# Completion semaphores of the transposing DMAs in the second closing phase

A Trainium2 kernel in raw Bass, reviewed for correctness before it was run.

## The reference

~~~python
import jax, jax.numpy as jnp
from jax import lax
import numpy as np
D_MODEL = 2048
BATCH = 1
SEQ = 256
DEPTH = 2
PLE_DIM = 256
N_MIXERS = 2
RET_HEADS = 8
RET_QK_DIM = D_MODEL // RET_HEADS
RET_V_DIM = 2 * D_MODEL // RET_HEADS
RET_PROJ = 2 * RET_HEADS * RET_QK_DIM + 2 * RET_HEADS * RET_V_DIM
RET_CHUNK = 128
ROPE_BASE = 10000.0
POOL_WIDTH = 2 * D_MODEL
POOL_WINDOWS = (2, 4, 8, 16)
POOL_GROUPS = len(POOL_WINDOWS)
POOL_GROUP_DIM = POOL_WIDTH // POOL_GROUPS
N_RET_LAYERS = (DEPTH + 1) // 2
N_POOL_LAYERS = DEPTH // 2
NORM_EPS = 1e-6
GN_EPS = 1e-5
kernel_name = "retnet_pool_interleaved_hybrid"
def rms_norm(x, gain):
    x32 = x.astype(jnp.float32)
    y = x32 * lax.rsqrt(jnp.mean(x32 * x32, axis=-1, keepdims=True) + NORM_EPS)
    return (y * gain.astype(jnp.float32)).astype(x.dtype)
def rotate_pairs(x, cos, sin):
    xr = x.reshape(x.shape[:-1] + (x.shape[-1] // 2, 2))
    x0, x1 = xr[..., 0], xr[..., 1]
    out = jnp.stack([x0 * cos - x1 * sin, x1 * cos + x0 * sin], axis=-1)
    return out.reshape(x.shape)
def retention_branch(xn, w_in, w_out):
    b, s, _ = xn.shape
    h, dk, dv, c = RET_HEADS, RET_QK_DIM, RET_V_DIM, RET_CHUNK
    n = s // c
    f32 = jnp.float32
    q, k, v, g = jnp.split(xn @ w_in, [h * dk, 2 * h * dk, 2 * h * dk + h * dv], axis=-1)
    q = q.reshape(b, s, h, dk).astype(f32)
    k = k.reshape(b, s, h, dk).astype(f32)
    v = v.reshape(b, s, h, dv).astype(f32)
    pos = jnp.arange(s, dtype=f32)
    freq = ROPE_BASE ** (-jnp.linspace(0.0, 1.0, dk // 2, dtype=f32))
    ang = pos[:, None] * freq[None, :]
    cos = jnp.cos(ang)[None, :, None, :]
    sin = jnp.sin(ang)[None, :, None, :]
    q = rotate_pairs(q, cos, sin)
    k = rotate_pairs(k, cos, sin) * (dk ** -0.5)
    log_gamma = jnp.log1p(-(2.0 ** (-5.0 - jnp.arange(h, dtype=f32))))
    idx = jnp.arange(c, dtype=f32)
    diff = idx[:, None] - idx[None, :]
    inner_decay = jnp.where(diff[None] >= 0,
                            jnp.exp(jnp.maximum(diff, 0.0)[None] * log_gamma[:, None, None]),
                            0.0)
    q_decay = jnp.exp((idx + 1.0)[:, None] * log_gamma[None, :])
    k_decay = jnp.exp((c - 1.0 - idx)[:, None] * log_gamma[None, :])
    chunk_decay = jnp.exp(c * log_gamma)
    qc = q.reshape(b, n, c, h, dk)
    kc = k.reshape(b, n, c, h, dk)
    vc = v.reshape(b, n, c, h, dv)
    scores = jnp.einsum('bnihd,bnjhd->bnhij', qc, kc) * inner_decay
    y_inner = jnp.einsum('bnhij,bnjhv->bnihv', scores, vc)
    def step(state, inp):
        q_n, k_n, v_n = inp
        y = jnp.einsum('bihd,bhdv->bihv', q_n, state) * q_decay[None, :, :, None]
        state = state * chunk_decay[None, :, None, None] + jnp.einsum(
            'bjhd,bjhv->bhdv', k_n * k_decay[None, :, :, None], v_n)
        return state, y
    state0 = jnp.zeros((b, h, dk, dv), f32)
    _, y_cross = lax.scan(step, state0, (jnp.moveaxis(qc, 1, 0), jnp.moveaxis(kc, 1, 0),
                                         jnp.moveaxis(vc, 1, 0)))
    y = (y_inner + jnp.moveaxis(y_cross, 0, 1)).reshape(b, s, h, dv)
    mu = jnp.mean(y, axis=-1, keepdims=True)
    var = jnp.mean(jnp.square(y - mu), axis=-1, keepdims=True)
    y = ((y - mu) * lax.rsqrt(var + GN_EPS)).reshape(b, s, h * dv).astype(xn.dtype)
    return (jax.nn.silu(g) * y) @ w_out
def pool_branch(xn, w_in, w_group, scale, w_out):
    b, s, _ = xn.shape
    u, g = jnp.split(xn @ w_in, 2, axis=-1)
    u32 = u.astype(jnp.float32)
    csum = jnp.cumsum(u32, axis=1)
    t = jnp.arange(s)
    outs = []
    for gi, w in enumerate(POOL_WINDOWS):
        lo, hi = gi * POOL_GROUP_DIM, (gi + 1) * POOL_GROUP_DIM
        c_g = csum[..., lo:hi]
        c_lag = jnp.pad(c_g, ((0, 0), (w, 0), (0, 0)))[:, :s]
        cnt = jnp.minimum(t + 1, w).astype(jnp.float32)[None, :, None]
        outs.append((c_g - c_lag) / cnt - u32[..., lo:hi])
    d = jnp.stack(outs, axis=2).astype(xn.dtype)
    mixed = jnp.einsum('bsgc,gce->bsge', d, w_group).reshape(b, s, POOL_WIDTH) * scale
    return (mixed * jax.nn.silu(g)) @ w_out
def setup_inputs(seed: int = 0) -> dict:
    key = jax.random.key(seed)
    ks = jax.random.split(key, 16)
    nrm = jax.random.normal
    f32 = jnp.float32
    x = nrm(ks[0], (BATCH, SEQ, D_MODEL), f32)
    p = nrm(ks[1], (DEPTH, BATCH, SEQ, PLE_DIM), f32)
    ret_norm = 1.0 + 0.02 * nrm(ks[2], (N_RET_LAYERS, D_MODEL), f32)
    ret_w_in = nrm(ks[3], (N_RET_LAYERS, D_MODEL, RET_PROJ), f32) * D_MODEL ** -0.5
    ret_w_out = nrm(ks[4], (N_RET_LAYERS, RET_HEADS * RET_V_DIM, D_MODEL), f32) * (RET_HEADS * RET_V_DIM) ** -0.5
    pool_norm = 1.0 + 0.02 * nrm(ks[5], (N_POOL_LAYERS, D_MODEL), f32)
    pool_w_in = nrm(ks[6], (N_POOL_LAYERS, D_MODEL, 2 * POOL_WIDTH), f32) * D_MODEL ** -0.5
    pool_w_group = nrm(ks[7], (N_POOL_LAYERS, POOL_GROUPS, POOL_GROUP_DIM, POOL_GROUP_DIM), f32) * POOL_GROUP_DIM ** -0.5
    pool_scale = 1.0 + 0.1 * nrm(ks[8], (N_POOL_LAYERS, POOL_WIDTH), f32)
    pool_w_out = nrm(ks[9], (N_POOL_LAYERS, POOL_WIDTH, D_MODEL), f32) * POOL_WIDTH ** -0.5
    ple_norm = 1.0 + 0.02 * nrm(ks[10], (DEPTH, D_MODEL), f32)
    ple_w_gate = nrm(ks[11], (DEPTH, D_MODEL, D_MODEL), f32) * D_MODEL ** -0.5
    ple_w_proj = nrm(ks[12], (DEPTH, PLE_DIM, D_MODEL), f32) * PLE_DIM ** -0.5
    final_norm = 1.0 + 0.02 * nrm(ks[13], (D_MODEL,), f32)
    return {"x": x, "p": p, "ret_norm": ret_norm, "ret_w_in": ret_w_in, "ret_w_out": ret_w_out,
            "pool_norm": pool_norm, "pool_w_in": pool_w_in, "pool_w_group": pool_w_group,
            "pool_scale": pool_scale, "pool_w_out": pool_w_out, "ple_norm": ple_norm,
            "ple_w_gate": ple_w_gate, "ple_w_proj": ple_w_proj, "final_norm": final_norm}
def reference(x, p, ret_norm, ret_w_in, ret_w_out, pool_norm, pool_w_in, pool_w_group,
              pool_scale, pool_w_out, ple_norm, ple_w_gate, ple_w_proj, final_norm):
    h = x
    for i in range(DEPTH):
        j = i // N_MIXERS
        if i % N_MIXERS == 0:
            h = h + retention_branch(rms_norm(h, ret_norm[j]), ret_w_in[j], ret_w_out[j])
        else:
            h = h + pool_branch(rms_norm(h, pool_norm[j]), pool_w_in[j], pool_w_group[j],
                                pool_scale[j], pool_w_out[j])
        gate = jax.nn.sigmoid(rms_norm(h, ple_norm[i]) @ ple_w_gate[i])
        h = h + gate * (p[i] @ ple_w_proj[i])
    return rms_norm(h, final_norm)
_drawn_inputs = setup_inputs
def setup_inputs(seed=0):
    import zlib
    import numpy as np
    out = dict(_drawn_inputs(seed))
    spreads = {}
    factors = {'ret_norm': 2.847, 'pool_norm': 5.36, 'ple_norm': 50.847, 'final_norm': 7.686}
    for name, (base, spread) in spreads.items():
        noise = np.random.default_rng([zlib.crc32(name.encode()), seed]).standard_normal(out[name].shape)
        drawn = base * np.exp(spread * noise) if base else spread * noise
        out[name] = __import__('jax').numpy.asarray(drawn.astype(out[name].dtype))
    for name, factor in factors.items():
        out[name] = (out[name] * factor).astype(out[name].dtype)
    return out
~~~

## The kernel before

This version failed with a semaphore race:

~~~text
SemaphoreRace: Activation (I-5648) waits for semaphore $145 halvesT_landed >= 1024, which can be met by SP (I-687) (incremented it to 1008), SP (I-688) (incremented it to 1024) and also by SP (I-695) (incremented it to 1040), SP (I-696) (incremented it to 1056): on hardware the wait may pass after either.
~~~

Parts that the change does not touch are left out, as marked.

~~~python
from contextlib import ExitStack
import concourse.bass as bass
from concourse import mybir
F32 = mybir.dt.float32
F32R = mybir.dt.float32r
I32 = mybir.dt.int32
U16 = mybir.dt.uint16
ALU = mybir.AluOpType
ACT = mybir.ActivationFunctionType
AX = mybir.AxisListType
P = 128
D = 2048
TT = 2
SEQ = TT * P
COL = 512
NC = D // COL
KD = D // P
HEADS = 8
DK = D // HEADS
WINDOWS = (2, 4, 8, 16)
GROUPS = len(WINDOWS)
GDIM = 2 * D // GROUPS
KG = GDIM // P
KP = 2
NORM_EPS = 1e-6
GN_EPS = 1e-5
UNIT = 2
PIECE = 4
RING = 4
RAW = 4
KD_U = KD // UNIT
RO_U = COL // P // UNIT
PO_U = KG // UNIT
HEAD_U = 3 * KD_U + NC * RO_U
GROUP_U = 4 * KD_U + 2 * PO_U + NC * PO_U
EMB_U = NC
GATE_U = NC * KD_U
RET0 = 0
RET1 = 3 * KD_U
CLOSE_A = RET1 + (HEADS - 1) * HEAD_U
POOL0 = CLOSE_A + EMB_U + NC * RO_U + GATE_U
POOL1 = POOL0 + 4 * KD_U + 2 * PO_U
CLOSE_B = POOL1 + (GROUPS - 1) * GROUP_U
UNITS = CLOSE_B + EMB_U + NC * PO_U + GATE_U
PIECES = UNITS * UNIT // PIECE
STAGES = 5
MAGIC = 0x5F3759DF
NEWTON = 3
LAST = ((0, 0, COL, "C"), (1, 0, COL, "C"))
RS_STEPS = 3 + 3 * NEWTON
HEAD_STEPS = 3 + RS_STEPS
O_RET = (HEADS - 2) * NC
WARM = 18
PAD = WINDOWS[-1] // 2
WINDOW_STEPS = 5
U_FIRST = (KD_U + 3, 2 * KD_U + 3)
U_LATER = (2 * KD_U - 2, 3 * KD_U - 2)
LANDING = 7
TURNS = 2 * (HEADS - 1)
Z0 = EMB_U + NC * RO_U
Z1 = EMB_U + NC * PO_U
H_TURNS = (tuple((2, c, Z0 + KD_U * (c + 1) + 6, Z0 + KD_U * (c + 1) + (13 if c < 2 else 11)) for c in range(NC - 1)),
           tuple((3, c, EMB_U + PO_U * (c + 1) + 3, join) for c, join in enumerate((Z1 - 3, Z1 + 1, Z1 + 4))))
BY_PE = [(1, c) for c in range(NC)] + [(2, c) for c in range(NC - 1, NC)] + [(3, c) for c in range(NC - 1, NC)]
POOL_TURNS = TURNS + len(H_TURNS[0])
CLOSE_TURNS = POOL_TURNS + 4 * GROUPS - 2
LATE = 3
LAST_X = 6
FIRST = [(p, k) for k in range(4) for p in "AC"] + [("A", k) for k in range(4, KD_U)] + [("C", k) for k in range(4, KD_U)]
FIRST_X = {FIRST.index(("A", k)): k for k in range(1, KD_U)}
# ... lines 71 to 78 left out
def trunk(nc, stream, first0, first1, x, xT, pT, gains, pool_scale, final_gain, rope, decay, wider, counts, ident, out):
    with ExitStack() as ctx:
        def sb(name, shape, dt):
            return ctx.enter_context(nc.sbuf_tensor(name, shape, dt))
        def sem(name):
            return ctx.enter_context(nc.semaphore(name))
# ... lines 85 to 98 left out
        LINE = 512
# ... lines 100 to 124 left out
        ARENA_KB = 48
# ... lines 126 to 163 left out
        half_oT = KG // 2 * SEQ * 4
        in_close = (turn_buffers("_r", oT0 + half_oT, oT0 + KG * SEQ * 4 + half_oT, arena0 + 32 * 1024),
                    [turn_buffers(f"_p{i}", halves_at, halvesT_at, sig0) for i, (halves_at, halvesT_at) in enumerate(
                        ((arena0 + 40 * 1024, arena0 + 44 * 1024), (pT_hi0, pT_lo0)))])
        acc = {n: [ctx.enter_context(nc.psum_tensor(f"acc{n}{t}", [P, COL], F32)) for t in range(TT)] for n in "ABC"}
        side = [ctx.enter_context(nc.psum_tensor(f"side{b}", [P, COL], F32)) for b in range(2)]
        w_landed = [sem(f"w_landed{s}") for s in range(RAW)]
        first_landed = [sem(f"first_landed{b}") for b in range(UNIT)]
        xT_landed = [sem(f"xT_landed{c}") for c in range(NC)]
        first_hi = sem("first_hi")
        first_lo = sem("first_lo")
        x0_hi = sem("x0_hi")
        x0_ready = sem("x0_ready")
        zero_ready = sem("zero_ready")
        gain_landed = sem("gain_landed")
        x_landed = [sem(f"x_landed{c}") for c in range(NC)]
        p_landed = sem("p_landed")
        rope_landed = sem("rope_landed")
        dec_landed = sem("dec_landed")
        idn_landed = sem("idn_landed")
        pscale_landed = sem("pscale_landed")
        inv_landed = sem("inv_landed")
        fgain_landed = sem("fgain_landed")
        stored = sem("stored")
        hi_ready = sem("hi_ready")
        lo_ready = sem("lo_ready")
        unit_used = sem("unit_used")
        p_hi = sem("p_hi")
        p_split = sem("p_split")
        hT_done = sem("hT_done")
        hT_hi = sem("hT_hi")
        xT_ready = sem("xT_ready")
        ssq_ready = sem("ssq_ready")
        rs_ready = sem("rs_ready")
        qk_read = sem("qk_read")
        qk_ready = sem("qk_ready")
        qkT_done = sem("qkT_done")
        qkT_hi_ready = sem("qkT_hi_ready")
        qkT_ready = sem("qkT_ready")
        st_done = sem("st_done")
        halves_ready = sem("halves_ready")
        halvesT_landed = sem("halvesT_landed")
        words_ready = sem("words_ready")
        turn_begun = sem("turn_begun")
        pr_whole = sem("pr_whole")
        pr_hi_ready = sem("pr_hi_ready")
        pr_ready = sem("pr_ready")
        v_hi_ready = sem("v_hi_ready")
        v_ready = sem("v_ready")
        y_done = sem("y_done")
        sig_ready = sem("sig_ready")
        g_read = sem("g_read")
        y_gated = sem("y_gated")
        yT_done = sem("yT_done")
        yT_hi = sem("yT_hi")
        yT_ready = sem("yT_ready")
        o_read = sem("o_read")
        e_read = sem("e_read")
        z_read = sem("z_read")
        h_ready = sem("h_ready")
        u_ready = sem("u_ready")
        d_scaled = sem("d_scaled")
        d_hi_ready = sem("d_hi_ready")
        d_ready = sem("d_ready")
        psig_ready = sem("psig_ready")
        pg_ready = sem("pg_ready")
        m_ready = sem("m_ready")
        mT_done = sem("mT_done")
        mT_hi = sem("mT_hi")
        mT_ready = sem("mT_ready")
        fin_ready = sem("fin_ready")
        out_v = sem("out_v")
        out_a = sem("out_a")
        tile_done = sem("tile_done")
        z_tile = sem("z_tile")
        ssq_tile = sem("ssq_tile")
        rs_tile = sem("rs_tile")
        fin_tile = sem("fin_tile")
        h_tile = sem("h_tile")
        dve_step = sem("dve_step")
        block = ctx.enter_context(nc.Block())
        @block.sync
        def _(sp):
            def x_chunk(c):
                sp.dma_start(h[:, :, c * COL:(c + 1) * COL],
                             x[:, c * COL:(c + 1) * COL].rearrange("(t p) d -> p t d", p=P)).then_inc(x_landed[c], 16)
            def piece(s):
                sp.dma_start(w_raw[:, s, :], stream[s, :, :]).then_inc(w_landed[s], 16)
            sp.dma_start(first[:, 0:KD + SEQ + COL], first0).then_inc(first_landed[0], 16)
            sp.dma_start(w_raw[:, 0, UNIT * COL:], stream[0, :, UNIT * COL:]).then_inc(w_landed[0], 16)
            def xT_part(c):
                cols = x_cols(4 * c, 4 * c + 4)
                sp.dma_start(xT_raw[:, cols], xT[:, cols]).then_inc(xT_landed[c], 16)
            rounds = stream.rearrange("(i s) p n -> i s p n", s=RAW)
            def next_round(i, s):
                sp.wait_ge(lo_ready, i * (2 * RAW) + (2 * s + 2 - 2 * RAW))
                sp.dma_start(w_raw[:, s, :], rounds[i, s, :, :]).then_inc(w_landed[s], 16)
            piece(1)
            xT_part(1)
            x_chunk(0)
            piece(2)
            x_chunk(1)
            piece(3)
            xT_part(2)
            x_chunk(2)
            next_round(1, 0)
            x_chunk(3)
            xT_part(3)
            next_round(1, 1)
            sp.dma_start(ropec[:], rope[0]).then_inc(rope_landed, 16)
            sp.dma_start(ropes[:], rope[1]).then_inc(rope_landed, 16)
            next_round(1, 2)
            next_round(1, 3)
            def transpose_halves(bufs):
                for t in range(TT):
                    sp.dma_start_transpose(bufs[1][:, :, t * P:(t + 1) * P],
                                           bufs[0][:, t, :, :].rearrange("p two n -> p (two n)")).then_inc(halvesT_landed, 16)
            def pieces(u0, u1, loop, n, turns, bufs):
                for q in range(u0 // 2, u1 // 2):
                    for j, u in enumerate(turns):
                        if u == 2 * q - u0:
                            sp.wait_ge(halves_ready, n + (2 * j + 2))
                            sp.sem_inc(turn_begun, 1)
                            transpose_halves(bufs[j])
                    next_round(loop + q // RAW, q % RAW)
            pieces(2 * 2 * RAW, RET1, 0, 0, (), ())
            with sp.Fori(1, HEADS) as hd:
                pieces(RET1, RET1 + HEAD_U, (hd - 1) * (HEAD_U // (2 * RAW)), hd * 4 - 4, (12, 20), [in_emb] * 2)
            pieces(CLOSE_A, POOL0, 0, 2 * TURNS, [H_TURNS[0][c][2] + 8 for c in range(2)], [in_close[0]] * 2)
            pieces(POOL0, POOL1, 0, 2 * TURNS + 4, (H_TURNS[0][2][2] + 8 - (POOL0 - CLOSE_A), 20, 28), [in_close[0], in_emb, in_emb])
            with sp.Fori(1, GROUPS) as g:
                pieces(POOL1, POOL1 + GROUP_U, (g - 1) * (GROUP_U // (2 * RAW)), g * 8 + (2 * POOL_TURNS - 4), (10, 16, 22, 30),
                       [in_emb] * 4)
            pieces(CLOSE_B, UNITS, 0, 2 * CLOSE_TURNS, [at_u + 9 for _stage, _c, at_u, _join in H_TURNS[1]], [in_close[1][c % 2] for c in range(3)])
            sp.wait_ge(out_v, 2)
            sp.wait_ge(out_a, 2)
            sp.dma_start(out[0:P, :], emb[:, 0, :]).then_inc(stored, 16)
            sp.wait_ge(out_v, 3)
            sp.wait_ge(out_a, 3)
            sp.dma_start(out[P:, 0:2 * COL], emb[:, 1, 0:2 * COL]).then_inc(stored, 16)
            sp.wait_ge(out_v, 4)
            sp.dma_start(out[P:, 3 * COL:], emb[:, 1, 3 * COL:]).then_inc(stored, 16)
            sp.wait_ge(stored, 4 * 16)
        @block.gpsimd
        def _(pool):
            pool.wait_ge(xT_landed[NC - 1], 16)
            pool.dma_start(idn[:], ident).then_inc(idn_landed, 16)
            pool.dma_start(gain[:], gains).then_inc(gain_landed, 16)
            pool.dma_start(pscale[:], pool_scale).then_inc(pscale_landed, 16)
            pool.wait_ge(rope_landed, 32)
            pool.dma_start(dec[:], decay).then_inc(dec_landed, 16)
            pool.dma_start(p_raw, pT).then_inc(p_landed, 16)
            pool.wait_ge(yT_done, 1)
            pool.dma_start(wide[:], wider).then_inc(inv_landed, 16)
            pool.dma_start(inv[:], counts).then_inc(inv_landed, 16)
            pool.wait_ge(d_ready, 2 * GROUPS)
            pool.dma_start(fgain[:], final_gain).then_inc(fgain_landed, 16)
        @block.tensor
        def _(pe):
            def products(t, s, pair, hi, lo, k0, first, last, a=0, n=COL):
                for b in range(UNIT):
                    xh = hi[:, k0 + b, t * P:(t + 1) * P]
                    xl = lo[:, k0 + b, t * P:(t + 1) * P]
                    wh = w_hi[:, s, b * COL + a:b * COL + a + n]
                    wl = w_lo[:, s, b * COL + a:b * COL + a + n]
                    pe.matmul(acc[pair][t][:, 0:n], xh, wh, start=first and b == 0, stop=False)
                    pe.matmul(acc[pair][t][:, 0:n], xh, wl, start=False, stop=False)
                    mm = pe.matmul(acc[pair][t][:, 0:n], xl, wh, start=False, stop=last and b == UNIT - 1)
                return mm
            def unit(u, base, pair, hi, lo, k0, first, last, seg=0):
                pe.wait_ge(lo_ready, base + (u + 1))
                for t in range(TT):
                    mm = products(t, (seg + u) % RING, pair, hi, lo, k0, first, last)
                mm.then_inc(unit_used, 1)
            def transpose4(src, tiles):
                for j in range(4):
                    for t in range(TT):
                        mm = pe.transpose(side[j // 2][:, (j % 2) * SEQ + t * P:(j % 2) * SEQ + (t + 1) * P],
                                          src(t)[:, tiles + j * P:tiles + (j + 1) * P], idn[:])
                return mm
            def h_transposes(stage, c):
                pe.wait_ge(h_ready, NC * (stage - 1) + c + 1)
                i = BY_PE.index((stage, c))
                if i:
                    pe.wait_ge(xT_ready, NC * (BY_PE[i - 1][0] - 1) + BY_PE[i - 1][1] + 1)
                transpose4(lambda t: h[:, t, :], c * COL).then_inc(hT_done, 1)
            def y_transposes(hd):
                pe.wait_ge(y_gated, hd + 1)
                transpose4(lambda t: yn[:, t, :], 0).then_inc(yT_done, 1)
            def qk_transposes(hd):
                pe.wait_ge(qk_ready, hd + 1)
                transpose4(lambda t: qk[:, t, :], 0).then_inc(qkT_done, 1)
            def scores(hd):
                pe.wait_ge(qkT_ready, hd + 1)
                for keys, queries, o in ((slice(0, P), slice(0, SEQ), 0), (slice(P, SEQ), slice(P, SEQ), SEQ)):
                    for j in range(2):
                        st = side[0][:, o:o + queries.stop - queries.start]
                        kh, kl = qkT_hi[:, 2 + j, keys], qkT_lo[:, 2 + j, keys]
                        qh, ql = qkT_hi[:, j, queries], qkT_lo[:, j, queries]
                        pe.matmul(st, kh, qh, start=j == 0, stop=False)
                        pe.matmul(st, kh, ql, start=False, stop=False)
                        mm = pe.matmul(st, kl, qh, start=False, stop=j == 1)
                mm.then_inc(st_done, 1)
            def values(hd):
                pe.wait_ge(pr_ready, hd + 1)
                pe.wait_ge(v_ready, hd + 1)
                for b, cols, t, a, e in ((0, slice(0, P), 0, True, True), (1, slice(P, SEQ), 0, True, False),
                                         (1, slice(SEQ, SEQ + P), 1, False, True)):
                    pe.matmul(side[b][:], pr_hi[:, cols], v_hi[:, t, :], start=a, stop=False)
                    pe.matmul(side[b][:], pr_hi[:, cols], v_lo[:, t, :], start=False, stop=False)
                    mm = pe.matmul(side[b][:], pr_lo[:, cols], v_hi[:, t, :], start=False, stop=e)
                mm.then_inc(y_done, 1)
            def first_units():
                for u in range(2):
                    for b in range(UNIT):
# ... lines 379 to 382 left out
                        for t in range(TT):
                            pe.matmul(acc["AC"[u]][t][:], xa_hi[:, b, t * P:(t + 1) * P], wh, start=b == 0, stop=False)
                        pe.wait_ge(x0_ready, b + 1)
                        for t in range(TT):
                            pe.matmul(acc["AC"[u]][t][:], xa_lo[:, b, t * P:(t + 1) * P], wh, start=False, stop=False)
                        pe.wait_ge((first_lo, lo_ready)[b], u + 1)
                        for t in range(TT):
                            mm = pe.matmul(acc["AC"[u]][t][:], xa_hi[:, b, t * P:(t + 1) * P], wl, start=False, stop=False)
                    mm.then_inc(unit_used, 1)
            def first_head():
# ... lines 393 to 539 left out
            pe.wait_ge(zero_ready, 1)
            for _i in range(WARM):
                pe.matmul(side[0][:], junk[:, 0, 0:P], junk[:, 0, :], start=True, stop=True)
            first_head()
            with pe.Fori(1, HEADS) as hd:
                head(hd, hd * HEAD_U + (RET1 - HEAD_U))
            close(0, CLOSE_A, CLOSE_A % RING, RO_U)
            group(0, POOL0, True, POOL0 % RING)
            with pe.Fori(1, GROUPS) as g:
                group(g, g * GROUP_U + (POOL1 - GROUP_U), False, POOL1 % RING)
            close(1, CLOSE_B, CLOSE_B % RING, PO_U)
            for i, (t, a, n, pair) in enumerate(LAST):
                for k in range(KD_U - RING, KD_U):
                    if i == 0:
                        pe.wait_ge(lo_ready, UNITS - KD_U + k + 1)
                    mm = products(t, (UNITS - KD_U + k) % RING, pair, xb_hi, xb_lo, k * UNIT, False, k == KD_U - 1, a, n)
                mm.then_inc(tile_done, 1)
        @block.scalar
        def _(act):
            def split_hi(u, base, seg, landings):
                r = (seg + u) % (2 * RAW)
                if u % 2 == 0:
                    act.wait_ge(w_landed[r // 2], landings(u))
                if not (isinstance(base, int) and base + u < RING):
                    act.wait_ge(unit_used, base + (u + 1 - RING))
                act.copy(w_hi[:, r % RING, :], w_raw[:, r // 2, (r % 2) * 1024:(r % 2 + 1) * 1024]).then_inc(hi_ready, 1)
            def landed(base):
                return lambda u: ((base + u) // (2 * RAW) + 1) * 16
            def squares(stage, c):
                if stage * NC + c:
                    act.wait_ge(ssq_ready, stage * NC + c)
                if stage == 0:
                    act.wait_ge(x_landed[c], 16)
                for t in range(TT):
                    sq = act.activation(junk[:, t, :], h[:, t, c * COL:(c + 1) * COL],
                                        ACT.Square, accum_out=ssq[:, stage, t, c:c + 1])
                sq.then_inc(ssq_ready, 1)
            def stream_hi(stage, c):
                hi = xb_hi if stage % 2 else xa_hi
                if (stage, c) in BY_PE:
                    act.wait_ge(hT_done, BY_PE.index((stage, c)) + 1)
                for j in range(4):
                    k = 4 * c + j
                    src = side[j // 2][:, (j % 2) * SEQ:(j % 2 + 1) * SEQ]
                    if (stage, c) not in BY_PE:
                        src = (in_close[0] if stage == 2 else in_close[1][0])[2][:, j, :]
                    cp = act.activation(hi[:, k, :], src, ACT.Copy, scale=gain[:, stage, k:k + 1])
                    if j % 2:
                        cp.then_inc(hT_hi, 1)
            def x0_hi_part(k):
                act.wait_ge(xT_landed[k // 4], 16)
                if k == UNIT:
                    act.wait_ge(x0_ready, UNIT)
                act.activation(xa_hi[:, k, :], xT_raw[:, x_cols(k, k + 1)], ACT.Copy, scale=gain0[:, k:k + 1]).then_inc(x0_hi, 1)
            def first_units_hi():
                for u in range(2):
                    for b in range(UNIT):
                        if u == 0:
                            act.wait_ge(first_landed[b], 16)
                        if u == 1 and b == 0:
                            act.wait_ge(w_landed[0], 16)
                        i = u * UNIT + b
                        act.copy(w_hi[:, u, b * COL:(b + 1) * COL], w_first[b] if u == 0 else w_raw[:, 0, i * COL:(i + 1) * COL]
                                 ).then_inc((first_hi, hi_ready)[b], 1)
            def v_hi_part(hd, done):
                act.wait_ge(unit_used, done)
                for t in range(TT):
                    act.activation(v_hi[:, t, :], acc["C"][t][:], ACT.Copy, scale=rs[:, 0, t:t + 1]).then_inc(v_hi_ready, 1)
            def pr_hi_part(hd):
                act.wait_ge(pr_whole, hd + 1)
                act.copy(pr_hi[:], pr[:]).then_inc(pr_hi_ready, 1)
            def halves_of(src, bufs):
                for t in range(TT):
                    act.copy(bufs[0][:, t, :, :], src[:, t, :].bitcast(U16).rearrange("p (n two) -> p two n", two=2)
                             ).then_inc(halves_ready, 1)
            def words_of(n, bufs, dst):
                act.wait_ge(halvesT_landed, n * (16 * TT) + 16 * TT)
                for i in range(2):
                    act.copy(dst[:].bitcast(U16).rearrange("p k (n two) -> p two k n", two=2)[:, i, :, :],
                             bufs[1][:, 4 * i:4 * i + 4, :]).then_inc(words_ready, 1)
            def h_halves(stage, c):
                act.wait_ge(h_ready, NC * (stage - 1) + c + 1)
                halves_of(h[:, :, c * COL:(c + 1) * COL], in_close[0] if stage == 2 else in_close[1][c % 2])
            def h_words(stage, c, turn):
                bufs = in_close[0] if stage == 2 else in_close[1][c % 2]
                if stage > 1 and c:
                    act.wait_ge(xT_ready, NC * (stage - 1) + c)
                words_of(turn, bufs, bufs[2])
                act.wait_ge(words_ready, turn * 2 + 2)
                stream_hi(stage, c)
            def qk_halves(hd):
                act.wait_ge(qk_ready, hd + 1)
                halves_of(qk, in_emb)
            def qk_words(hd):
                act.wait_ge(yT_ready, hd)
                words_of(hd * 2 - 1, in_emb, words)
                act.wait_ge(words_ready, hd * 4)
                for b in range(2):
                    act.copy(qkT_hi[:, 2 * b:2 * b + 2, :], words[:, 2 * b:2 * b + 2, :]).then_inc(qkT_hi_ready, 1)
            def y_halves(hd):
                act.wait_ge(y_gated, hd + 1)
                halves_of(yn, in_emb)
            def y_words(hd):
                act.wait_ge(qkT_ready, hd + 1)
                words_of(hd * 2, in_emb, words)
                act.wait_ge(words_ready, hd * 4 + 2)
                for b in range(2):
                    act.copy(oT_hi[:, 2 * b:2 * b + 2, :], words[:, 2 * b:2 * b + 2, :]).then_inc(yT_hi, 1)
            def qkT_hi_part(hd):
                act.wait_ge(qkT_done, hd + 1)
                for b in range(2):
                    act.copy(qkT_hi[:, 2 * b:2 * b + 2, :], side[b][:].rearrange("p (k n) -> p k n", n=SEQ)
                             ).then_inc(qkT_hi_ready, 1)
            def g_sigmoid(hd, done):
                act.wait_ge(unit_used, done)
                for t in range(TT):
                    act.activation(sig[:, t, :], acc["B"][t][:], ACT.Sigmoid, scale=rs[:, 0, t:t + 1]).then_inc(sig_ready, 1)
            def y_hi_part(hd):
                act.wait_ge(yT_done, 1)
                for b in range(2):
                    act.copy(oT_hi[:, 2 * b:2 * b + 2, :], side[b][:].rearrange("p (k n) -> p k n", n=SEQ)
                             ).then_inc(yT_hi, 1)
            def emb_out(layer, c, base):
                act.wait_ge(unit_used, base + c + 1)
                for t in range(TT):
                    cp = act.copy(emb[:, t, c * COL:(c + 1) * COL], acc["AC"[c % 2]][t][:])
                cp.then_inc(e_read, 1)
            def z_sigmoid(layer, c, done):
                act.wait_ge(unit_used, done)
                for t in range(TT):
                    sg = act.activation(sig[:, t, :], acc["ACBC"[c]][t][:], ACT.Sigmoid,
                                        scale=rs[:, 2 * layer + 1, t:t + 1])
                sg.then_inc(z_read, 1)
            def finished(n, stage):
                act.wait_ge(h_ready, n + 1)
                squares(stage, n % NC)
            def u_part(n, pair, done):
                act.wait_ge(unit_used, done)
                for t in range(TT):
                    cp = act.activation(u[:, t, :], acc[pair][t][:], ACT.Copy, scale=rs[:, 2, t:t + 1])
                cp.then_inc(u_ready, 1)
            def u_halves(n):
                act.wait_ge(u_ready, n + 1)
                halves_of(u, in_emb)
            def uT_part(n, turn):
                if not (isinstance(n, int) and n == 0):
                    act.wait_ge(d_scaled, n)
                words_of(turn, in_emb, uT)
            def m_halves(n, c):
                act.wait_ge(m_ready, n + 1)
                halves_of(gm[:, c, :, :], in_emb)
            def m_words(n, k0, c, turn):
                if c:
                    act.wait_ge(mT_ready, n)
                words_of(turn, in_emb, words)
                act.wait_ge(words_ready, turn * 2 + 2)
                for j in range(4):
                    cp = act.activation(oT_hi[:, 4 * c + j, :], words[:, j, :], ACT.Copy, scale=pscale[:, bass.ds(k0 + j, 1)])
                    if j % 2:
                        cp.then_inc(mT_hi, 1)
            def d_hi_part(n, c):
                act.wait_ge(d_scaled, n + 1)
                for b in range(2):
# ... lines 703 to 748 left out
            def group(g, base, first, seg, landings):
                o = 0 if first else NC * PO_U
                n2 = g * 2
                turn = POOL_TURNS if first else POOL_TURNS - 2 + g * 4
                turns = U_FIRST if first else U_LATER
                for u in range(4 * KD_U + 2 * PO_U + o):
# ... lines 755 to 765 left out
                    if not first and u == KD_U - 2:
                        m_words(n2 - 2, g * KG - KG, 0, turn)
                        m_halves(n2 - 1, 1)
                    if not first and u == 2 * KD_U - 3:
                        m_words(n2 - 1, g * KG - KG // 2, 1, turn + 1)
                    if u == KD_U + 2:
                        if first:
# ... lines 773 to 776 left out
                    for i, at_u in enumerate(turns):
                        if u == at_u:
                            u_halves(n2 + i)
                        if u == at_u + LANDING:
                            uT_part(n2 + i, turn + (i if first else i + 2))
                        if u == at_u + LANDING + WINDOW_STEPS + 1:
                            d_hi_part(n2 + i, i)
                    if u == 3 * KD_U + o + 2:
                        pg_sigmoid(n2, "A", base + (3 * KD_U + o), first)
                    if u == 4 * KD_U + o + 2:
                        pg_sigmoid(n2 + 1, "C", base + (4 * KD_U + o), False)
            def close(layer, base, ou):
                seg = base % (2 * RAW)
# ... lines 790 to 831 left out
            with act.Fori(1, HEADS) as hd:
                head(hd, hd * HEAD_U + (RET1 - HEAD_U), False,
                     lambda u: hd * (HEAD_U // 8 * 16) + ((RET1 - HEAD_U + u) // 8 + 1) * 16)
            act.wait_ge(gain_landed, 16)
# ... lines 836 to 838 left out
            with act.Fori(1, GROUPS) as g:
                group(g, g * GROUP_U + (POOL1 - GROUP_U), False, POOL1 % 8,
                      lambda u: g * (GROUP_U // 8 * 16) + ((POOL1 - GROUP_U + u) // 8 + 1) * 16)
            close(1, CLOSE_B, PO_U)
# ... lines 843 to 869 left out
        def _(dve):
            own = Steps(dve, dve_step)
            def split_lo(u, base, seg):
                r = (seg + u) % (2 * RAW)
                dve.wait_ge(hi_ready, base + (u + 1))
                dve.tensor_tensor(w_lo[:, r % RING, :], w_raw[:, r // 2, (r % 2) * 1024:(r % 2 + 1) * 1024],
                                  w_hi[:, r % RING, :].bitcast(F32), ALU.subtract).then_inc(lo_ready, 1)
            def rsqrt(dst, src, scale, eps):
                w = dst.shape[-1]
                nx, nt, ni = (a[:, 0:w] for a in (nx2, nt2, ni2))
                own.mark(dve.tensor_scalar(nx, src, scale, eps, ALU.mult, ALU.add))
                own.wait()
                own.mark(dve.tensor_scalar(ni, nx.bitcast(I32), 1, None, ALU.logical_shift_right))
                own.wait()
                own.mark(dve.tensor_scalar(dst.bitcast(I32), ni, -1, MAGIC, ALU.mult, ALU.add))
                own.wait()
                for i in range(NEWTON):
                    own.mark(dve.scalar_tensor_tensor(out=nt, in0=dst, scalar=-0.5, in1=nx, op0=ALU.mult, op1=ALU.mult))
                    own.wait()
                    own.mark(dve.tensor_tensor(nt, nt, dst, ALU.mult))
                    own.wait()
                    ins = dve.scalar_tensor_tensor(out=dst, in0=nt, scalar=1.5, in1=dst, op0=ALU.add, op1=ALU.mult)
                    if i < NEWTON - 1:
                        own.mark(ins)
# ... lines 894 to 901 left out
            def stream_lo(stage, c):
                hi, lo = (xb_hi, xb_lo) if stage % 2 else (xa_hi, xa_lo)
                for j in range(4):
# ... lines 905 to 908 left out
                    if (stage, c) not in BY_PE:
                        src = (in_close[0] if stage == 2 else in_close[1][0])[2][:, j, :]
                    ins = dve.scalar_tensor_tensor(
                        out=lo[:, k, :], in0=src,
# ... lines 913 to 932 left out
            def rotate(hd, done):
                dve.wait_ge(unit_used, done)
                for t in range(TT):
                    heads = acc["A"][t][:].rearrange("p (two d) -> p two d", d=DK)
                    dve.scalar_tensor_tensor(out=qk[:, t, :].rearrange("p (two d) -> p two d", d=DK), in0=heads,
                                             scalar=rs[:, 0, t:t + 1],
                                             in1=ropec[:, t, :].unsqueeze(1).to_broadcast([P, 2, DK]),
                                             op0=ALU.mult, op1=ALU.mult)
                    swapped = acc["A"][t][:].rearrange("p (h i two) -> p h i two", two=2, i=DK // 2)[:, :, :, ::-1]
                    ins = dve.scalar_tensor_tensor(
                        out=qk2[:, t, :].rearrange("p (h i two) -> p h i two", two=2, i=DK // 2), in0=swapped,
                        scalar=rs[:, 0, t:t + 1],
                        in1=ropes[:, t, :].rearrange("p (i two) -> p i two", two=2).unsqueeze(1)
                        .to_broadcast([P, 2, DK // 2, 2]),
                        op0=ALU.mult, op1=ALU.mult)
# ... lines 948 to 1004 left out
            def add_gated(n):
# ... lines 1006 to 1009 left out
                dve.tensor_tensor(h[:, :, c * COL:(c + 1) * COL], h[:, :, c * COL:(c + 1) * COL], sig[:], ALU.add
                                  ).then_inc(h_ready, 1)
            def window_step(g, n, i, turn):
                a, b = sums[(i + 1) % 2], sums[i % 2]
                core = slice(PAD, PAD + SEQ)
                if i == 0:
                    dve.wait_ge(words_ready, turn * 2 + 2)
                    if not (isinstance(n, int) and n == 0):
                        dve.wait_ge(d_ready, n)
# ... lines 1019 to 1046 left out
            def mix(n, c, pair, done):
# ... lines 1048 to 1050 left out
                ins.then_inc(m_ready, 1)
            def m_lo_part(n, k0, c, last=False):
                for j in range(4):
                    if j % 2 == 0:
# ... lines 1055 to 1061 left out
            def head(hd, base, first):
# ... lines 1063 to 1065 left out
                for u in range(2 if first else 0, 3 * KD_U + o):
# ... lines 1067 to 1077 left out
                    if not first and u == KD_U + 3:
                        y_lo_part(hd - 1, False)
                    if u == (KD_U + 2 if not first else 14):
                        if first:
# ... lines 1082 to 1102 left out
            def group(g, base, first, seg):
                o = 0 if first else NC * PO_U
                n2 = g * 2
                turn = POOL_TURNS if first else POOL_TURNS - 2 + g * 4
                turns = U_FIRST if first else U_LATER
                for u in range(4 * KD_U + 2 * PO_U + o):
# ... lines 1109 to 1132 left out
                    for i, at_u in enumerate(turns):
# ... lines 1134 to 1136 left out
                        if 0 <= step <= WINDOW_STEPS:
                            window_step(g, n2 + i, step, turn + (i if first else i + 2))
                        if step == WINDOW_STEPS + 1:
                            d_lo_part(n2 + i, i)
# ... lines 1141 to 1197 left out
            with dve.Fori(1, HEADS) as hd:
                own.base = hd * HEAD_STEPS + (start - HEAD_STEPS)
                head(hd, hd * HEAD_U + (RET1 - HEAD_U), False)
            assert own.n == HEAD_STEPS, own.n
            own.base, own.n = 0, start + (HEADS - 1) * HEAD_STEPS
# ... lines 1203 to 1208 left out
            with dve.Fori(1, GROUPS) as g:
                own.base = g * steps + (start - steps)
                group(g, g * GROUP_U + (POOL1 - GROUP_U), False, POOL1 % 8)
            assert own.n == steps, own.n
            own.base, own.n = 0, start + (GROUPS - 1) * steps
# ... lines 1214 to 1267 left out
def _tables():
# ... lines 1269 to 1282 left out
    return {
        "rope": rope.astype(f), "decay": decay.astype(f), "wider": np.tile(wider.reshape(1, -1), (P, 1)).astype(f),
        "counts": np.broadcast_to(inv[None], (P, GROUPS, SEQ)).astype(f), "ident": np.eye(P, dtype=f),
    }
def _stream(ret_in, ret_out, pool_in, pool_group, pool_out, gate_w, proj_w):
# ... lines 1288 to 1302 left out
    DV = 2 * DK
# ... lines 1304 to 1328 left out
def kernel(x, p, ret_norm, ret_w_in, ret_w_out, pool_norm, pool_w_in, pool_w_group, pool_scale, pool_w_out,
# ... lines 1330 to 1352 left out
    }
    nc = bacc.Bacc("TRN2", target_bir_lowering=False, num_devices=1)
    arrays = {f"in_{k}_dram": np.ascontiguousarray(v) for k, v in arrays.items()}
    args = {k[3:-5]: nc.dram_tensor(k, v.shape, F32, kind="ExternalInput").ap() for k, v in arrays.items()}
    out = nc.dram_tensor("out_dram", (SEQ, D), F32, kind="ExternalOutput").ap()
# ... lines 1358 to 1361 left out
~~~

## The change

In the second closing phase the first three column chunks of h are split into 16-bit halves, transposed by DMA and joined into words again, through two alternating buffer sets. Two of these turns can now be in flight at once, so their landings must be told apart. The change gives the turn in the second buffer set its own semaphore, `second_landed`. The other two turns stay on the running count `halvesT_landed`, and the third turn's threshold is lowered by one turn to match.

~~~diff
--- before.py
+++ after.py
@@ -238,8 +238,9 @@
         z_tile = sem("z_tile")
         ssq_tile = sem("ssq_tile")
         rs_tile = sem("rs_tile")
         fin_tile = sem("fin_tile")
+        second_landed = sem("second_landed")
         h_tile = sem("h_tile")
         dve_step = sem("dve_step")
         block = ctx.enter_context(nc.Block())
         @block.sync
@@ -273,19 +274,19 @@
             sp.dma_start(ropec[:], rope[0]).then_inc(rope_landed, 16)
             sp.dma_start(ropes[:], rope[1]).then_inc(rope_landed, 16)
             next_round(1, 2)
             next_round(1, 3)
-            def transpose_halves(bufs):
+            def transpose_halves(bufs, landing):
                 for t in range(TT):
                     sp.dma_start_transpose(bufs[1][:, :, t * P:(t + 1) * P],
-                                           bufs[0][:, t, :, :].rearrange("p two n -> p (two n)")).then_inc(halvesT_landed, 16)
+                                           bufs[0][:, t, :, :].rearrange("p two n -> p (two n)")).then_inc(landing, 16)
             def pieces(u0, u1, loop, n, turns, bufs):
                 for q in range(u0 // 2, u1 // 2):
                     for j, u in enumerate(turns):
                         if u == 2 * q - u0:
                             sp.wait_ge(halves_ready, n + (2 * j + 2))
                             sp.sem_inc(turn_begun, 1)
-                            transpose_halves(bufs[j])
+                            transpose_halves(bufs[j], halvesT_landed if bufs[j] is not in_close[-1][-1] else second_landed)
                     next_round(loop + q // RAW, q % RAW)
             pieces(2 * 2 * RAW, RET1, 0, 0, (), ())
             with sp.Fori(1, HEADS) as hd:
                 pieces(RET1, RET1 + HEAD_U, (hd - 1) * (HEAD_U // (2 * RAW)), hd * 4 - 4, (12, 20), [in_emb] * 2)
@@ -611,10 +612,13 @@
             def halves_of(src, bufs):
                 for t in range(TT):
                     act.copy(bufs[0][:, t, :, :], src[:, t, :].bitcast(U16).rearrange("p (n two) -> p two n", two=2)
                              ).then_inc(halves_ready, 1)
-            def words_of(n, bufs, dst):
-                act.wait_ge(halvesT_landed, n * (16 * TT) + 16 * TT)
+            def words_of(n, bufs, dst, apart=False):
+                if apart:
+                    act.wait_ge(second_landed, 16 * TT)
+                else:
+                    act.wait_ge(halvesT_landed, n * (16 * TT) + 16 * TT)
                 for i in range(2):
                     act.copy(dst[:].bitcast(U16).rearrange("p k (n two) -> p two k n", two=2)[:, i, :, :],
                              bufs[1][:, 4 * i:4 * i + 4, :]).then_inc(words_ready, 1)
             def h_halves(stage, c):
@@ -623,9 +627,9 @@
             def h_words(stage, c, turn):
                 bufs = in_close[0] if stage == 2 else in_close[1][c % 2]
                 if stage > 1 and c:
                     act.wait_ge(xT_ready, NC * (stage - 1) + c)
-                words_of(turn, bufs, bufs[2])
+                words_of(turn - (stage == 3 and c == 2), bufs, bufs[2], stage == 3 and c == 1)
                 act.wait_ge(words_ready, turn * 2 + 2)
                 stream_hi(stage, c)
             def qk_halves(hd):
                 act.wait_ge(qk_ready, hd + 1)
~~~

## The check

The check is the build for the chip, then a run in the instruction-level simulator with its race detector on. The run must end, and the outputs must be finite and agree with the reference within bounds. The ways it can end:

A. it passes
B. a data race: two accesses to the same memory (SBUF, PSUM or DRAM) that nothing orders, a PSUM bank conflict among them
C. a semaphore race: a wait that different increments can meet, or an increment or clear that is not ordered with a wait and can change what the wait sees
D. deadlock or hang: instructions wait on each other for ever, whether the build finds the cycle, the simulator stops, or the run times out
E. NaN or inf turns up in an output or on the way
F. wrong values: finite, but they differ from the reference by more than the check allows
G. a read of memory that was never written or still holds another tile's data, or an access out of bounds
H. the build refuses the kernel: no space, an operand or instruction that the hardware rules do not allow, or a check of the builder such as low-precision accumulation
I. the chip stops the program with an error

## The review, before the run

**Turn numbers.** `TURNS` = 14, `POOL_TURNS` = 14 + 3 = 17 and `CLOSE_TURNS` = 17 + 16 − 2 = 31. SP issues 14 turns in the head loop, 2 in the first close, 1 + 2 in the first group and 3 × 4 in the group loop, which is 31. Each turn adds 2 × 16, so `halvesT_landed` stands at 992 when the last close begins. The old failing threshold, 1024, is turn 31, chunk 0 of stage 3.

**Which DMA increments what.** The last `pieces` call passes `[in_close[1][c % 2] for c in range(3)]`. `in_close[-1][-1]` is the same object as `in_close[1][1]`, so the `is not` test picks only c = 1. The other calls pass `in_emb` or `in_close[0]`, which are different objects. `halvesT_landed` therefore goes 992 → 1024 (c = 0) → 1056 (c = 2), and `second_landed` goes 0 → 32.

**Which wait asks for what.**
- c = 0: `words_of(31, …)` waits for 1024.
- c = 1: `apart` is true and the wait is `second_landed` ≥ 32, the full sum of both transfers.
- c = 2: `turn - (stage == 3 and c == 2)` is 32, so the wait is 1056.

Stage 2 and the `in_emb` callers keep `apart=False` and their old numbers.

**Can c = 2 meet the wait for 1024?** `H_TURNS[1]` gives halves at u = 11, 15, 19 and joins at u = 17, 21, 24. SP issues c = 2 only after `halves_ready` reaches 62 + 6 = 68. ACT supplies that at u = 19, after its own wait for 1024 at u = 17. The order is closed.

c = 2 can still be in flight beside c = 1, because halves at 19 precede the join at 21. Those two now count on different semaphores. All earlier turns use one buffer set at a time.

**Other counters.** `words_ready` still gains two per turn, and `act.wait_ge(words_ready, turn * 2 + 2)` uses the unreduced turn. `halves_ready` and `turn_begun` are untouched.

**Buffers.**
- c = 2 reuses the halves of set 0 after ACT has seen c = 0 land. Its DMA overwrites the transposed half after `words_of` for c = 0 has read it, since the `words_ready` wait precedes the u = 19 copies.
- c = 1 uses `pT_hi0` and `pT_lo0`. Their readers are the four embedding units. By u = 15 `split_hi` has waited for `unit_used` ≥ base + 12, so those matmuls are done.
- Both sets share the word buffer at `sig0`. `act.wait_ge(xT_ready, NC * (stage - 1) + c)` holds the next join until the previous chunk has been consumed. Gate sigmoids write `sig` only after the first gate column, past u = 24.
- All transposes come from the SP queue, so there is one crossbar stream.

**Deadlock.** SP reaches relative unit 24 once 16 units are split, and 28 once 20 are split. ACT joins these at 21 and 24. By then SP has issued weights through units 23 and 27, so neither side needs the other's later step. Gate unit Z1 + 2 = 22 first needs chunk 1, joined at 21. Unit 24 first needs chunk 2, and ACT asks for that unit to be used only at u = 28.

**Build.** One more semaphore puts the numbering in the 180s, under the 256 that the Trainium skill's overview gives. The names resolve through the enclosing scope, and subtracting a bool from an int is harmless. No shape, dtype or numeric step changes.

**Least trusted place.** The body of `close` on ACT and DVE is not shown. A direct wait on `halvesT_landed` there with the old total of 1088 would hang. The joins after u = 17 may also never have run under the detector. All visible waits go through `words_of`, and the visible constants fit the order above.

A 0.86, B 0.04, C 0.04, D 0.02, E 0.005, F 0.02, G 0.005, H 0.005, I 0.005

Forecast: A.

## The result

The version read memory that it had not written, or went out of bounds.

~~~text
RuntimeError: Attempt to read data for sbuf tensor words_p0_84 (id: 68) accessed memory that's potentially conflicting with
  - words_p1_87 (line 115, 
~~~

## The repair

A later version passed the same check. Against the failing version:

~~~diff
--- before.py
+++ after.py
@@ -622,19 +622,20 @@
                     act.copy(dst[:].bitcast(U16).rearrange("p k (n two) -> p two k n", two=2)[:, i, :, :],
                              bufs[1][:, 4 * i:4 * i + 4, :]).then_inc(words_ready, 1)
             def h_halves(stage, c):
                 act.wait_ge(h_ready, NC * (stage - 1) + c + 1)
                 halves_of(h[:, :, c * COL:(c + 1) * COL], in_close[0] if stage == 2 else in_close[1][c % 2])
             def h_words(stage, c, turn):
                 bufs = in_close[0] if stage == 2 else in_close[1][c % 2]
                 if stage > 1 and c:
                     act.wait_ge(xT_ready, NC * (stage - 1) + c)
-                words_of(turn - (stage == 3 and c == 2), bufs, bufs[2], stage == 3 and c == 1)
+                words_of(turn - (stage == 3 and c == 2), bufs, (in_close[0] if stage == 2 else in_close[1][0])[2],
+                         stage == 3 and c == 1)
                 act.wait_ge(words_ready, turn * 2 + 2)
                 stream_hi(stage, c)
             def qk_halves(hd):
                 act.wait_ge(qk_ready, hd + 1)
                 halves_of(qk, in_emb)
             def qk_words(hd):
                 act.wait_ge(yT_ready, hd)
                 words_of(hd * 2 - 1, in_emb, words)
                 act.wait_ge(words_ready, hd * 4)
~~~

## Why

**The fault is a write through one tensor name and a read of the same bytes through another.** The close-1 word buffers come from `turn_buffers(f"_p{i}", halves_at, halvesT_at, sig0)` for `i` = 0 and 1. The halves and transposed halves get different addresses in the two sets, while the last argument is `sig0` both times. So `words_p0` and `words_p1` are two SBUF tensors over the same bytes.

The writer chooses its name by parity. `h_words` sets `bufs = in_close[0] if stage == 2 else in_close[1][c % 2]` and passes `bufs[2]` as the destination. For chunks 0 to 2 of stage 3 the readers take set 0 whatever the parity: `stream_hi` and `stream_lo` both use `src = (in_close[0] if stage == 2 else in_close[1][0])[2][:, j, :]`.

**Counting the chunks of stage 3.** `Z1` = 4 + 4 × 4 = 20, so `H_TURNS[1]` joins chunks 0, 1 and 2 at units 17, 21 and 24.
- Chunk 0: `c % 2` is 0. `words_of` writes `words_p0` and the streams read `words_p0`. The names agree.
- Chunk 1: `c % 2` is 1. The two copies in `words_of`, one for each 16-bit half, fill every word through `words_p1`. The bytes now belong to that tensor. `stream_hi(3, 1)` follows, and (3, 1) is not in `BY_PE`, so it reads `words_p0`. The simulator refuses such a read of bytes that belong to another tensor. This matches the message: a read of `words_p0_84` conflicting with `words_p1_87`.
- Chunk 2 would write and read `words_p0` again.

The waits play no part. `act.wait_ge(words_ready, turn * 2 + 2)` orders the copies before the read correctly, and the refusal concerns only which tensor owns the bytes.

**The mismatch is older than the change.** The previous version already had `words_of(turn, bufs, bufs[2])` beside the same reader lines. Its run was reported first for the wait on `halvesT_landed >= 1024`, which is turn 31, chunk 0, ahead of chunk 1's join in ACT's code order. Once the semaphores were separated, the next fault showed.

**The repair** changes one argument: the destination becomes `(in_close[0] if stage == 2 else in_close[1][0])[2]`, the very expression the readers use. Chunk 1 is then written and read as `words_p0`. For stage 2 and for chunks 0 and 2 of stage 3 the expression yields the same tensor as before. The wrapped line with `stage == 3 and c == 1` and the threshold `turn - (stage == 3 and c == 2)` are unchanged and have nothing to do with the fault.

The repair does not switch a check off. The read now goes through the tensor that was written, which cures the aliasing at its source. Since both names start at `sig0`, it moves no data to another address. The later version passed with `second_landed` kept, so the semaphore change itself stands.

**Not settled.** The message is cut off and does not name the reading instruction. `stream_hi` on ACT and `stream_lo` on DVE both have the mismatch, and part of `stream_lo` is left out. The body of `turn_buffers` is left out too; that its third element is the words tensor follows from the names and from the use of `bufs[2]`.

## On a chip

Probably no harm on a chip: both tensors are placed at `sig0`, so the read would fetch the bytes that the ordered copies had just written, and only the simulator's record of which tensor owns the bytes objects. This rests on the code, with equal shapes inferred from both coming out of `turn_buffers`; no hardware run is shown.

## The review in hindsight

The review forecast A and gave G 0.005. The reasoning went wrong after "Both sets share the word buffer at `sig0`", which is true of the address. From there it treated the two tensors as one buffer and checked only the order in time, through `act.wait_ge(xT_ready, NC * (stage - 1) + c)`. That order does hold. It assumed without checking that every reader uses the tensor that the writer used.

Two printed lines side by side would have shown otherwise. `h_words` writes `bufs[2]` with `bufs` chosen by `c % 2`, while `stream_hi` reads `in_close[1][0]` for each of chunks 0 to 2 of stage 3. Putting c = 1 into both gives `words_p1` written and `words_p0` read. The review even put c = 1 through the semaphore lines of the same function, but not through its destination.

It placed the least trust in the unseen body of `close`, although the two mismatched expressions are printed. The same paragraph rightly warned that the joins after u = 17 may never have run under the detector; chunk 1's join is at u = 21. Its semaphore arithmetic (992, 1024, 1056 and the separate 32) fits the later version, which kept those numbers and passed.

## What to carry to other kernels

Where several tensors are laid over one address, follow each value by tensor name as well as by time: the simulator can refuse a read through one name of bytes last written through another, even when the waits are right and the bytes are the same. When the writer picks a buffer by parity, put each index into the reader's expression as well and compare. A run that stops at a race says little about code that comes after it, so once that race is repaired, read the later steps again, including lines the change did not touch.
